# A change to a kernel

A Trainium2 kernel in raw Bass for eight cores. Each change is traced through the code before it is run; then its result is given, and at the end why.

## The inputs

From the reference program:

~~~python
D_MODEL = 1024
BATCH = 1
SEQ = 1024
DEPTH = 2
DEC_BATCH = 8
DEC_SEQ = 16
PAST_LEN = 128
CHUNK = 64
Q_BLOCK = 128
ROPE_THETA = 10000.0
EPS = 1e-6
N_A = DEPTH // 2
N_B = DEPTH - N_A
A_HEADS = 8
A_HEAD_DIM = 64
A_V_DIM = 2 * A_HEAD_DIM
A_QK = 2 * A_HEADS * A_HEAD_DIM
A_WIDTH = A_HEADS * A_V_DIM
A_IN = 2 * A_QK + 2 * A_WIDTH
B_HEADS = 8
B_NOPE = 128
B_ROPE = 64
B_V = 128
B_WIDTH = B_HEADS * B_V
KV_LORA = 256
Q_LORA = 384
B_IN = Q_LORA + B_WIDTH
MLA_SCALE = (B_NOPE + B_ROPE) ** -0.5
kernel_name = 'yoco_diffattn_mla_stream_step'
_drawn_inputs = setup_inputs
def setup_inputs(seed: int = 0) -> dict:
    key = jax.random.key(seed)
    ks = jax.random.split(key, 24)
    nrm = lambda k, shape, scale: jax.random.normal(k, shape, jnp.float32) * scale
    gain = lambda k, shape: 1.0 + 0.02 * jax.random.normal(k, shape, jnp.float32)
    return {
        'x_prompt': nrm(ks[0], (BATCH, SEQ, D_MODEL), 1.0),
        'x_sample': nrm(ks[1], (DEC_BATCH, DEC_SEQ, D_MODEL), 1.0),
        'cache_k_a': nrm(ks[2], (N_A, DEC_BATCH, PAST_LEN, 2 * A_HEADS, A_HEAD_DIM), 1.0),
        'cache_v_a': nrm(ks[3], (N_A, DEC_BATCH, PAST_LEN, A_HEADS, A_V_DIM), 1.0),
        'cache_ckv': nrm(ks[4], (DEC_BATCH, PAST_LEN, KV_LORA), 1.0),
        'cache_kpe': nrm(ks[5], (DEC_BATCH, PAST_LEN, B_ROPE), 1.0),
        'norm_a': gain(ks[6], (N_A, D_MODEL)),
        'w_in_a': nrm(ks[7], (N_A, D_MODEL, A_IN), D_MODEL ** -0.5),
        'lam_a': nrm(ks[8], (N_A, 4, A_HEAD_DIM), 0.1),
        'subln_a': gain(ks[9], (N_A, A_V_DIM)),
        'w_out_a': nrm(ks[10], (N_A, A_WIDTH, D_MODEL), A_WIDTH ** -0.5),
        'norm_kv': gain(ks[11], (D_MODEL,)),
        'w_dkv': nrm(ks[12], (D_MODEL, KV_LORA + B_ROPE), D_MODEL ** -0.5),
        'norm_ckv': gain(ks[13], (KV_LORA,)),
        'w_ukv': nrm(ks[14], (KV_LORA, B_HEADS * (B_NOPE + B_V)), KV_LORA ** -0.5),
        'norm_b': gain(ks[15], (N_B, D_MODEL)),
        'w_in_b': nrm(ks[16], (N_B, D_MODEL, B_IN), D_MODEL ** -0.5),
        'norm_cq': gain(ks[17], (N_B, Q_LORA)),
        'w_uq': nrm(ks[18], (N_B, Q_LORA, B_HEADS * (B_NOPE + B_ROPE)), Q_LORA ** -0.5),
        'w_out_b': nrm(ks[19], (N_B, B_WIDTH, D_MODEL), B_WIDTH ** -0.5),
        'norm_f': gain(ks[20], (D_MODEL,)),
    }
def setup_inputs(seed=0):
    import zlib
    import numpy as np
    out = dict(_drawn_inputs(seed))
    spreads = {}
    factors = {'norm_a': 2.735,
     'subln_a': 5.778,
     'norm_kv': 2.782,
     'norm_ckv': 2.692,
     'norm_b': 8.0,
     'norm_cq': 8.0,
     'norm_f': 2.942}
    for name, (base, spread) in spreads.items():
        noise = np.random.default_rng([zlib.crc32(name.encode()), seed]).standard_normal(out[name].shape)
        drawn = base * np.exp(spread * noise) if base else spread * noise
        out[name] = __import__('jax').numpy.asarray(drawn.astype(out[name].dtype))
    for name, factor in factors.items():
        out[name] = (out[name] * factor).astype(out[name].dtype)
    return out
~~~

## The kernel

This version passes the check below. Parts that the changes do not touch are left out, as marked.

~~~python
from contextlib import ExitStack
import concourse.bass as bass
from concourse import mybir
F32 = mybir.dt.float32
F32R = mybir.dt.float32r
BF16 = mybir.dt.bfloat16
I32 = mybir.dt.int32
ALU = mybir.AluOpType
ACT = mybir.ActivationFunctionType
AX = mybir.AxisListType
P = 128
CORES = 8
D = 1024
KC = D // P
TILES = 9
TOK = TILES * P
SAMPLE = 8
# ... lines 18 to 20 left out
OWN = [[SAMPLE, 0], [1, 2, 3], [4, 5], [6], [7], [7], [7], [7]]
OWN_MAX = max(len(own) for own in OWN)
# ... lines 23 to 28 left out
class Role:
    def __init__(self, core):
        self.core = core
        self.own = OWN[core]
        self.tiles = self.own if SAMPLE in self.own else list(range(max(self.own) + 1))
        sharing = [c for c in range(CORES) if OWN[c] == self.own]
# ... lines 35 to 37 left out
        self.own_at = [self.tiles.index(t) for t in self.own]
        self.sample = SAMPLE in self.tiles
    def named(self, name):
        return f"core{self.core}_{name}"
    def place(self, slot):
        return slot - SAMPLE + 1 if self.sample and slot else slot
    def key_tiles(self, tile):
        return list(range(SAMPLE, SLOTS)) if tile == SAMPLE else list(range(tile + 1))
# ... lines 46 to 48 left out
    def score_chunks(self, tile, bank0):
        n = len(self.key_tiles(tile)) * P
        k0 = self.key_tiles(tile)[0] * P
        parts = 3 if tile == SAMPLE else (2 if n > 512 else 1)
        w = n // parts
        return [(bank0 + j, k0 + j * w, w) for j in range(parts)]
# ... lines 55 to 57 left out
def f32(ap):
    return ap.bitcast(F32)
# ... lines 60 to 63 left out
def layer_a_heads(nc, dram, signals, spent, role, wide, xin, og, o_stored, load_heads, ident, consts):
# ... lines 65 to 67 left out
    GP = [sum(NG[:s]) for s in range(N)]
    GH = sum(NG)
# ... lines 70 to 72 left out
    with ExitStack() as ctx:
        def sb(name, shape, dt=F32):
            return ctx.enter_context(nc.sbuf_tensor(role.named(name), shape, dt))
        def ps(name, shape):
            return ctx.enter_context(nc.psum_tensor(role.named(name), shape, F32))
        def sem(name):
            spent.append(signals.enter_context(nc.semaphore(role.named(name))))
            return spent[-1]
        wh, wl = wide
        xTh, xTl = sb("a_xTh", [P, KC, N * P], F32R), sb("a_xTl", [P, KC, N * P], F32R)
        raw = sb("a_raw", [P, 4, 512])
        xraw = sb("a_xraw", [P, 2, KC, P])
        ga = sb("a_ga", [P, KC])
# ... lines 86 to 91 stand in the diff
        aT = sb("a_aT", [P, max(MOST, 3), P])
        xcos, xsin = sb("a_xcos", [P, 256]), sb("a_xsin", [P, 256])
        roped = sb("a_roped", [P, 2, 256])
        gtanh, gated = sb("a_gtanh", [P, P]), sb("a_gated", [P, P])
        gate = sb("a_gate", [P, 3, P])
        junk = sb("a_junk", [P, P])
        cs = sb("a_cs", [P, N, 96])
        sub = sb("a_sub", [P, P])
        MASK_K = 64 + (9 * P if role.sample else 0)
        masks = sb("a_masks", [P, 2 * P + MASK_K])
        lam4, lamp = aT[:, 0:2, :], aT[:, 2, :]
        lams = sb("a_lams", [P, 4])
        neglam = sb("a_neglam", [P, 1])
        nmax = sb("a_nmax", [P, 2])
        sums, rinv, ratio = sb("a_sums", [P, 2, 2]), sb("a_rinv", [P, 2, 2]), sb("a_ratio", [P, 1])
        ssq, coef = sb("a_ssq", [P, 2]), sb("a_coef", [P, 2])
        c1, c2, c3 = (sb(f"a_c{j}", [P, 1]) for j in range(3))
        pj = ps("a_pj", [P, 2, 512])
        sc = ps("a_sc", [P, 4, 512])
        tr = ps("a_tr", [P, 512])
        ops = ps("a_o", [P, 512])
        o_ps = ops[:, 0:P]
        small_loaded, cs_loaded = sem("a_small_loaded"), sem("a_cs_loaded")
        turn_loaded = sem("a_turn_loaded")
        raw_loaded = [sem(f"a_raw_loaded{j}") for j in range(4)]
        vc_loaded = sem("a_vc_loaded")
        k_stored = [sem(f"a_k_stored{j}") for j in range(2)]
        v_stored = [sem(f"a_v_stored{j}") for j in range(len(role.own))]
        lam_step, lam_exp, setup = sem("a_lam_step"), sem("a_lam_exp"), sem("a_setup")
        hi_split, w_split = sem("a_hi_split"), sem("a_w_split")
        proj_done, proj_free = sem("a_proj_done"), sem("a_proj_free")
# ... lines 123 to 128 stand in the diff
        squared, cchain, coef_ready, og_ready = sem("a_squared"), sem("a_cchain"), sem("a_coef_ready"), sem("a_og_ready")
        xT_loaded, xin_loaded = ([sem(f"a_{n}_loaded{j}") for j in range(2)] for n in ("xT", "xin"))
        x_hi, x_lo, xsquared, xms, r_ready, cs_ready = (sem(f"a_{n}") for n in
                                                        ("x_hi", "x_lo", "xsquared", "xms", "r_ready", "cs_ready"))
        masks_loaded, masks_ready, ga_loaded = sem("a_masks_loaded"), sem("a_masks_ready"), sem("a_ga_loaded")
        block = ctx.enter_context(nc.Block())
        def tile_of(c):
            return role.tiles[c % N]
        def gbase(c):
            return GH * (c // N) + GP[c % N]
        def items_in(c):
            h1 = c // N + 1
            a, b = (ITEMS * s // N for s in (c % N, c % N + 1))
            return [n for n in range(ITEMS * h1 + a, ITEMS * h1 + b) if n % ITEMS < KC or h1 < HEADS]
        def own_before(c, parity):
            return sum(1 for m in range(c + 1) if m % 2 == parity and m % N in role.own_at)
        def run_steps(step):
            for c in range(STEPS + 3):
                step(c, c < STEPS, 1 <= c <= STEPS, 2 <= c <= STEPS + 1, c >= 3)
        @block.sync
        def _(sp):
            def load_item(n):
                h, k = divmod(n, ITEMS)
                if h == HEADS:
                    src = dram["w_out_a"][k * P:(k + 1) * P, 0:512]
                elif k < KC:
                    src = dram["w_in_a"][h * D + k * P:h * D + (k + 1) * P, :]
                else:
                    mp, half = divmod(k - KC, 2)
                    src = dram["ck_a"][(2 * h + mp) * P:(2 * h + mp + 1) * P, half * 512:(half + 1) * 512]
# ... lines 159 to 174 left out
            def prologue():
                load_xT(0)
                sp.dma_start(ga[:], dram["norm_a"]).then_inc(ga_loaded, 16)
                sp.dma_start(consts["small"][:], dram["small"]).then_inc(ga_loaded, 16)
# ... lines 179 to 182 left out
                sp.dma_start(cs[:, 0, :], dram["cs"][:, role.tiles[0] * 96:(role.tiles[0] + 1) * 96]).then_inc(turn_loaded, 16)
                sp.dma_start(ident, dram["ident"]).then_inc(turn_loaded, 16)
                for n in range(4, KC):
                    load_item(n)
                for p, t in enumerate(role.tiles[1:], 1):
                    sp.dma_start(cs[:, p, :], dram["cs"][:, t * 96:(t + 1) * 96]).then_inc(cs_loaded, 16)
                load_xin(1)
                sp.dma_start(sub[:], dram["subln"]).then_inc(small_loaded, 16)
# ... lines 191 to 196 stand in the diff
                    load_vcache(0)
            def step(c, proj, mid, late, tail):
                if c + 2 < N:
                    load_xT(c + 2)
                    load_xin(c + 2)
                if proj:
                    for n in items_in(c):
                        load_item(n)
                if role.sample and c % N == min(3, N - 1) and c // N < HEADS - 1:
                    load_vcache(c // N + 1)
                if mid and (c - 1) % N in role.own_at:
# ... lines 208 to 213 left out
                    sp.dma_start(dram["v"][rows, :], v[:, h % 2, tile_of(m), :]).then_inc(v_stored[j], 16)
                if tail:
                    m, t = c - 3, tile_of(c - 3)
# ... lines 217 to 228 left out
        def _(pe):
# ... lines 230 to 241 left out
            def turn_qk(m):
                wait(pe, rope_done, m + 1)
                wait(pe, aT_copied, gbase(m - 1) if m >= 1 else 0)
                for j in range(2):
                    last = pe.transpose(tr[:, j * P:(j + 1) * P], roped[:, m % 2, j * P:(j + 1) * P], ident)
                last.then_inc(qk_turned, 1)
            def scores(m, mp):
                t = tile_of(m)
                if mp == 0:
                    pe.wait_ge(qk_lo, m + 1)
# ... lines 252 to 257 stand in the diff
                elif t == SAMPLE:
                    wait(pe, exp_done, 2 * m + 1)
                for j, (bank, k0, n) in enumerate(role.score_chunks(t, 2 * mp if t != SAMPLE else 0)):
                    out = sc[:, bank, 0:n]
                    pe.matmul(out, qh[:, mp, :], km[:, mp, k0:k0 + n], start=True, stop=False)
                    if t == SAMPLE:
                        r0 = k0 - SAMPLE * P
# ... lines 265 to 272 stand in the diff
                grp = role.groups(tile_of(m))
                if g >= len(grp):
                    return
                if g == 0:
                    wait(pe, a_ready, m + 1)
                    if m + 1 < STEPS:
                        pe.wait_ge(qk_lo, m + 2)
                        pe.wait_ge(q_doubled, m + 2)
                else:
                    wait(pe, aT_copied, gbase(m) + g)
                for j in range(len(grp[g])):
                    c0 = (4 * g + j) * P
                    last = pe.transpose(tr[:, j * P:(j + 1) * P], p0[:, m % 2, c0:c0 + P], ident)
                last.then_inc(a_turned, 1)
            def values(m, g):
                t = tile_of(m)
# ... lines 289 to 291 left out
                if g == 0:
                    wait(pe, og_ready, m)
                    if t == SAMPLE:
                        pe.wait_ge(vc_loaded, 16 * (m // N + 1))
                wait(pe, aT_copied, gbase(m) + g + 1)
                for j, slot in enumerate(grp[g]):
# ... lines 298 to 300 left out
            def step(c, proj, mid, late, tail):
# ... lines 302 to 311 left out
                if mid:
                    turn_qk(c - 1)
                cut = KC - 1 if mid and tile_of(c - 1) == SAMPLE else KC
# ... lines 315 to 318 left out
                if mid:
                    scores(c - 1, 0)
                if late and tile_of(c - 2) != SAMPLE:
# ... lines 322 to 324 left out
                if mid and tile_of(c - 1) != SAMPLE:
                    scores(c - 1, 1)
                if late and tile_of(c - 2) == SAMPLE:
# ... lines 328 to 333 left out
                if mid and tile_of(c - 1) == SAMPLE:
# ... lines 335 to 337 left out
        def _(act):
            def split_item(n):
# ... lines 340 to 344 left out
                else:
                    wait(act, s_done, 2 * (N * (h - 1) + 1))
                    mp, c0 = (k - KC) // 2, TILES * P + (k - KC) % 2 * 512
                    act.activation(km[:, mp, c0:c0 + 512], raw[:, n % 4, :], ACT.Copy).then_inc(hi_split, 1)
# ... lines 349 to 361 left out
            def copy_aT(m, g):
                grp = role.groups(tile_of(m))
# ... lines 364 to 370 left out
            def exps(m, mp):
                t = tile_of(m)
                ch = role.score_chunks(t, 2 * mp if t != SAMPLE else 0)
                n = ch[0][2] * len(ch)
                wait(act, max_done, 2 * m + mp + 1)
                if mp == 0:
# ... lines 377 to 381 left out
                act.activation(dst.rearrange("p (b n) -> p b n", b=len(ch)), sc[:, ch[0][0]:ch[0][0] + len(ch), 0:ch[0][2]],
                               ACT.Exp, bias=nmax[:, mp:mp + 1], accum_out=sums[:, m % 2, mp:mp + 1]).then_inc(exp_done, 1)
            def step(c, proj, mid, late, tail):
# ... lines 385 to 388 left out
                if mid:
                    m, t = c - 1, tile_of(c - 1)
# ... lines 391 to 399 left out
                    for mp, (own, other) in enumerate(halves):
                        act.activation(km[own, mp, t * P:(t + 1) * P], tr[own, P:2 * P], ACT.Copy)
                        last = act.activation(qh[own, mp, :], tr[own, 0:P], ACT.Copy, scale=A_SCALE)
                    last.then_inc(qk_hi, 1)
                    act.wait_ge(qk_hi, m + 1)
                    for mp, (own, other) in enumerate(halves):
                        last = act.activation(qh[other, mp, :], f32(qh[own, mp, :]), ACT.Copy)
# ... lines 407 to 412 left out
                if mid:
# ... lines 414 to 420 left out
                if mid:
# ... lines 422 to 436 left out
        def _(dve):
            def split_item(n):
# ... lines 439 to 442 left out
                elif k < KC:
                    dve.scalar_tensor_tensor(out=wl[:, h % 2, k, :], in0=raw[:, n % 4, :], scalar=ga[:, k:k + 1],
                                             in1=f32(wh[:, h % 2, k, :]), op0=ALU.mult, op1=ALU.subtract).then_inc(w_split, 1)
                else:
                    c0 = TILES * P + (k - KC) % 2 * 512
                    other = halves[(k - KC) // 2][1]
                    low = km[other, (k - KC) // 2, c0:c0 + 512]
                    dve.tensor_tensor(low, raw[other, n % 4, :], f32(low), ALU.subtract).then_inc(w_split, 1)
# ... lines 451 to 454 left out
            def scale_rotation(p):
# ... lines 456 to 460 left out
                dve.tensor_scalar(cs[:, p, :], cs[:, p, :], r[:, p:p + 1], None, ALU.mult).then_inc(cs_ready, 1)
            def prepare_gains():
                dve.wait_ge(small_loaded, 32)
                l4 = lam4.rearrange("p a (b n) -> p a b n", b=2)
                dve.tensor_tensor(lamp.rearrange("p (a n) -> p a n", a=2), l4[:, :, 0, :], l4[:, :, 1, :],
                                  ALU.mult).then_inc(lam_step, 1)
# ... lines 467 to 473 left out
                dve.tensor_scalar(sub[:], sub[:], 0.5 * (1.0 - LAM_INIT), None, ALU.mult).then_inc(setup, 1)
            def maximum(m, mp):
                t = tile_of(m)
                ch = role.score_chunks(t, 2 * mp if t != SAMPLE else 0)
                wait(dve, s_done, 2 * m + mp + 1)
                dve.tensor_reduce(nmax[:, mp:mp + 1], sc[:, ch[0][0]:ch[0][0] + len(ch), 0:ch[0][2]], AX.XY, ALU.max,
                                  negate=True).then_inc(max_done, 1)
            def step(c, proj, mid, late, tail):
                if late:
                    m = c - 2
                    n = len(role.key_tiles(tile_of(m))) * P
# ... lines 485 to 487 left out
                    dve.scalar_tensor_tensor(out=ratio[:], in0=sums[:, m % 2, 0:1], scalar=neglam[:],
                                             in1=rinv[:, m % 2, 1:2], op0=ALU.mult, op1=ALU.mult).then_inc(ratio_done, 1)
                    wait(dve, ratio_done, m + 1)
                    dve.scalar_tensor_tensor(out=p0[:, m % 2, 0:n], in0=p1[:, 0:n], scalar=ratio[:],
                                             in1=p0[:, m % 2, 0:n], op0=ALU.mult, op1=ALU.add).then_inc(a_ready, 1)
                if tail:
# ... lines 494 to 496 left out
                    dve.scalar_tensor_tensor(out=og[:, m % 2, :], in0=o_ps, scalar=coef[:, m % 2:m % 2 + 1],
                                             in1=gate[:, m % 3, :], op0=ALU.mult, op1=ALU.mult).then_inc(og_ready, 1)
                if mid:
                    m, t = c - 1, tile_of(c - 1)
                    wait(dve, qk_hi, m + 1)
                    keys = slice(t * P, (t + 1) * P)
                    for mp, (own, other) in enumerate(halves):
# ... lines 504 to 509 stand in the diff
                    dve.scalar_tensor_tensor(out=gated[:], in0=gtanh[:], scalar=1.0, in1=pj[:, m % 2, 384:512],
                                             op0=ALU.add, op1=ALU.mult).then_inc(proj_free, 1)
                if mid and tile_of(c - 1) == SAMPLE:
                    maximum(c - 1, 0)
                if proj:
                    t = c % N
                    if c < N:
# ... lines 517 to 521 left out
                    dve.tensor_tensor(xcos[:].rearrange("p (b n) -> p b n", n=32), x, cos, ALU.mult)
                    x = pj[:, c % 2, 0:256].rearrange("p (b n) -> p b n", n=64)
                    sin = cs[:, t, 32:96].unsqueeze(1).to_broadcast([P, 4, 64])
                    dve.tensor_tensor(xsin[:].rearrange("p (b n) -> p b n", n=64), x, sin, ALU.mult).then_inc(rope_mul, 1)
# ... lines 526 to 528 left out
                if mid:
                    if tile_of(c - 1) != SAMPLE:
# ... lines 531 to 537 left out
                    for n in items_in(c):
                        split_item(n)
            split_x(0)
            dve.wait_ge(ga_loaded, 32)
            for n in range(ITEMS):
                split_item(n)
                if n == 3:
                    split_x(1)
# ... lines 546 to 558 stand in the diff
            def token_factor(p):
                pool.wait_ge(xsquared, p + 1)
                pool.tensor_scalar(msx[:, p:p + 1], ssx[:, p:p + 1], 1.0 / D, EPS, ALU.mult, ALU.add).then_inc(xms, 1)
                pool.wait_ge(xms, 2 * p + 1)
                pool.tensor_tensor(r[:, p:p + 1], msx[:, p:p + 1], consts["mhalf"], ALU.pow).then_inc(xms, 1)
                pool.wait_ge(xms, 2 * p + 2)
                pool.tensor_scalar(halfr[:, p:p + 1], r[:, p:p + 1], 0.5, None, ALU.mult).then_inc(r_ready, 1)
            def step(c, proj, mid, late, tail):
                if mid:
                    m, t = c - 1, tile_of(c - 1)
# ... lines 569 to 577 left out
                if tail:
                    m = c - 3
                    r0 = rinv[:, m % 2, 0:1]
                    pool.wait_ge(squared, m + 1)
                    pool.tensor_scalar(c1[:], ssq[:, m % 2:m % 2 + 1], r0, r0, ALU.mult, ALU.mult).then_inc(cchain, 1)
                    pool.wait_ge(cchain, 3 * m + 1)
                    pool.tensor_tensor(c2[:], c1[:], consts["eps"], ALU.add).then_inc(cchain, 1)
                    pool.wait_ge(cchain, 3 * m + 2)
                    pool.tensor_tensor(c3[:], c2[:], consts["mhalf"], ALU.pow).then_inc(cchain, 1)
                    pool.wait_ge(cchain, 3 * m + 3)
                    pool.tensor_scalar(coef[:, m % 2:m % 2 + 1], c3[:], r0, r[:, m % N:m % N + 1], ALU.mult, ALU.mult).then_inc(coef_ready, 1)
                if mid:
                    m = c - 1
                    wait(pool, proj_free, m + 1)
                    wait(pool, og_ready, m - 2)
                    if c == 1:
                        pool.wait_ge(setup, 1)
                    pool.tensor_tensor(gate[:, m % 3, :], gated[:], sub[:], ALU.mult).then_inc(gate_ready, 1)
            pool.wait_ge(ga_loaded, 32)
            token_factor(0)
            run_steps(step)
def out_projection(nc, dram, signals, name, tiles, R, heads, fetched, x, w, wide, whole, split_before, kept, xT_next, after, gain, ident, consts):
    N = len(tiles)
    with ExitStack() as ctx:
        def sb(n, shape, dt=F32):
            return ctx.enter_context(nc.sbuf_tensor(f"{name}_{n}", shape, dt))
        def sem(n):
            return signals.enter_context(nc.semaphore(f"{name}_{n}"))
        def stored_to(t, parity):
            return sum(1 for m in range(t + 1) if m % 2 == parity and kept(m) is not None)
# ... lines 608 to 610 left out
        own = len(items)
# ... lines 612 to 640 left out
        at = {(k, t, j): 2 * n + j for n, (k, t) in enumerate(seq) for j in range(2)}
        if after is not None:
            ends = [KC * t // (N - 1) for t in range(N)]
            later = {t: list(range(own + ends[t - 1], own + ends[t])) for t in range(1, N)}
# ... lines 645 to 653 left out
        def _(sp):
# ... lines 655 to 672 left out
            for n in range(min(own, 4)):
# ... lines 674 to 677 left out
            for n in range(4, own):
# ... lines 679 to 704 left out
        def _(pe):
            def turn(kind, t):
# ... lines 707 to 711 left out
                for j in range(2):
# ... lines 713 to 716 left out
                    for k in range(4):
                        c0 = (4 * j + k) * P
                        last = pe.transpose(tps[:, n % 4, k * P:k * P + R], src[0:R, c0:c0 + P], ident[0:R, 0:R])
                    last.then_inc(turned, 1)
            turn("o", 0)
            for t in range(N):
# ... lines 723 to 725 left out
                for j in range(2):
                    for k in range(KC):
# ... lines 728 to 731 left out
                        n = j * KC + k - (2 * KC - own)
# ... lines 733 to 740 left out
        def _(act):
# ... lines 742 to 749 left out
            def split(n):
                (dst, _), _, width, scale = items[n]
# ... lines 752 to 755 left out
            for n in range(own):
# ... lines 757 to 781 left out
        def _(pool):
            for t in range(N):
# ... lines 784 to 786 left out
                pool.tensor_tensor(rms[0:R, t:t + 1], ms[0:R, t:t + 1], consts["mhalf"][0:R, :], ALU.pow).then_inc(r_ready, 1)
        @block.vector
        def _(dve):
# ... lines 790 to 795 left out
            def split(n):
                (high, dst), _, width, scale = items[n]
# ... lines 798 to 800 left out
                else:
                    dve.scalar_tensor_tensor(out=dst, in0=source(n), scalar=scale, in1=f32(high),
                                             op0=ALU.mult, op1=ALU.subtract).then_inc(w_lo, 1)
            lo("o", 0)
            for n in range(own):
# ... lines 806 to 808 left out
            for t in range(N):
# ... lines 810 to 819 left out
                if gain is None:
                    dve.tensor_scalar(xn[0:R, :], x1[0:R, t % 2, :], rms[0:R, t:t + 1], None, ALU.mult).then_inc(xn_ready, 1)
                else:
                    if t == 0:
                        dve.wait_ge(g_loaded, 16)
                    dve.scalar_tensor_tensor(out=xn[0:R, :], in0=x1[0:R, t % 2, :], scalar=rms[0:R, t:t + 1], in1=gt[0:R, :],
                                             op0=ALU.mult, op1=ALU.mult).then_inc(xn_ready, 1)
# ... lines 827 to 831 left out
def project_b(nc, dram, signals, spent, role, queries_up, xT, first, gains, latents, cs, cqT, gate, consts, ident):
    ckv, kpe = latents
    N, OWN, R = len(role.tiles), len(role.own), role.rows
    CHUNKS = [("dkv", KVL + ROPE), ("cq", QL), ("g", 384), ("g", 384), ("g", 256)]
    COL = [sum(w for _, w in CHUNKS[:j]) for j in range(len(CHUNKS))]
# ... lines 837 to 841 left out
    last_of = {ch: n for n, (ch, _) in enumerate(steps)}
    xTh, xTl = xT
    cqTh, cqTl = cqT
    with ExitStack() as ctx:
        def sb(n, shape, dt=F32):
            return ctx.enter_context(nc.sbuf_tensor(role.named(f"p_{n}"), shape, dt))
        def sem(n):
            return signals.enter_context(nc.semaphore(role.named(f"p_{n}")))
# ... lines 850 to 879 left out
        def _(sp):
# ... lines 881 to 885 left out
            for p, t in enumerate(role.tiles):
# ... lines 887 to 907 left out
        def _(pe):
            for n in range(STEPS + 2):
# ... lines 910 to 921 left out
                if N <= n - 2 < NORMED:
# ... lines 923 to 925 left out
                    for k in range(3):
                        last = pe.transpose(tr[:, j % 2, k * R:(k + 1) * R], cqn[0:R, j % 2, k * P:(k + 1) * P], ident[0:R, 0:R])
                    last.then_inc(turned, 1)
        @block.scalar
        def _(act):
# ... lines 931 to 961 left out
        def _(dve):
            def split(j):
# ... lines 964 to 966 left out
                dve.scalar_tensor_tensor(out=wl[ch % RING][:, k, 0:w], in0=raw[:, j % 4, 0:w],
                                         scalar=gains[:, min(ch, 1), k:k + 1], in1=f32(wh[ch % RING][:, k, 0:w]),
                                         op0=ALU.mult, op1=ALU.subtract).then_inc(w_split, 1)
            dve.wait_ge(small_loaded, 16 * (N + 1))
            for n in range(STEPS + 3):
                m = n - 1
                if 0 <= m < N:
# ... lines 974 to 977 left out
                    dve.tensor_tensor(xcos[:].rearrange("p (b n) -> p b n", n=32), x.rearrange("p (b n) -> p b n", n=32),
                                      cos, ALU.mult)
                    dve.tensor_tensor(xsin[:], x, cs[:, m, 32:96], ALU.mult).then_inc(rope_mul, 1)
                    dve.wait_ge(r_ready, m + 1)
                    dve.scalar_tensor_tensor(out=ckv[:, m, :], in0=pj[:, m % 2, 0:KVL], scalar=rms[:, m:m + 1],
                                             in1=gckv[:], op0=ALU.mult, op1=ALU.mult).then_inc(ckv_ready, 1)
                    dve.wait_ge(ckv_ready, m + 1)
                    dve.engine_nop().then_inc(proj_free, 1)
                elif N <= m < NORMED:
# ... lines 987 to 989 left out
                    dve.tensor_scalar(cqn[0:R, j % 2, :], pj[0:R, m % 2, 0:QL], rms[0:R, m:m + 1], None,
                                      ALU.mult).then_inc(cqn_ready, 1)
                    dve.wait_ge(cqn_ready, j + 1)
                    dve.engine_nop().then_inc(proj_free, 1)
                elif NORMED <= m < STEPS:
# ... lines 995 to 997 left out
                    dve.scalar_tensor_tensor(out=gate[0:R, j, GATE_COL[ch]:GATE_COL[ch] + w], in0=gtanh[0:R, 0:w], scalar=1.0,
                                             in1=pj[0:R, m % 2, 0:w], op0=ALU.add, op1=ALU.mult).then_inc(proj_free, 1)
# ... lines 1000 to 1008 left out
        def _(pool):
            for s in spent:
                pool.sem_clear(s)
            for m in range(NORMED):
# ... lines 1013 to 1019 left out
                pool.tensor_tensor(ms[0:count, m:m + 1], ssq[0:count, m:m + 1], consts["eps"][0:count, :], ALU.add).then_inc(ms_ready, 1)
                pool.wait_ge(ms_ready, m + 1)
                pool.tensor_tensor(rms[0:count, m:m + 1], ms[0:count, m:m + 1], consts["mhalf"][0:count, :], ALU.pow).then_inc(r_ready, 1)
def prepare_latent(nc, dram, signals, role, ahead, latents, cqT, weights, queries, keys, ident, consts):
# ... lines 1024 to 1027 left out
    ckvT, kr = keys
    N, OWN, R = len(role.tiles), len(role.own), role.rows
    with ExitStack() as ctx:
        def sb(n, shape, dt=F32):
            return ctx.enter_context(nc.sbuf_tensor(role.named(f"r_{n}"), shape, dt))
        def sem(n):
            return signals.enter_context(nc.semaphore(role.named(f"r_{n}")))
        DEEP = 4
# ... lines 1036 to 1046 left out
        ps = ctx.enter_context(nc.psum_tensor(role.named("r_ps"), [P, 8, 512], F32))
# ... lines 1048 to 1069 left out
        def _(sp):
            for j, t in enumerate(role.own):
# ... lines 1072 to 1075 left out
            for n, (k, half) in enumerate(CACHED):
# ... lines 1077 to 1088 left out
        def _(pe):
            def turn_keys(p):
                pe.wait_ge(k_lo, p + 1)
                wait(pe, kt_lo, p - DEEP + 1)
                bank = 3 + p % DEEP
                for k in range(2):
                    pe.transpose(ps[:, bank, k * P:(k + 1) * P], ckv[:, p, k * P:(k + 1) * P], ident)
                for k in range(2):
                    last = pe.transpose(ps[:, bank, (2 + k) * P:(3 + k) * P], f32(kdup[:, p % DEEP, k, :]), ident)
                last.then_inc(k_turned, 1)
            for j in range(OWN):
# ... lines 1100 to 1114 left out
                for h in range(HEADS):
                    last = pe.transpose(ps[:, 3 + h // 4, (h % 4) * P:(h % 4) * P + R], qn[0:R, h * P:(h + 1) * P], ident[0:R, 0:R])
# ... lines 1117 to 1125 left out
                for h in range(HEADS):
                    last = pe.transpose(ps[:, 1 + h // 4, (h % 4) * P:(h % 4) * P + R], f32(stack[0:R, h, :]), ident[0:R, 0:R])
                last.then_inc(st_turned, 1)
                pe.wait_ge(qlat_ready, 4 * (j + 1))
                for n in range(2 * HEADS):
                    last = pe.transpose(ps[:, 3 + n // 4, (n % 4) * P:(n % 4) * P + R], qlat[0:R, n * P:(n + 1) * P], ident[0:R, 0:R])
# ... lines 1132 to 1134 left out
        def _(act):
# ... lines 1136 to 1160 left out
            for n, (k, half) in enumerate(CACHED):
# ... lines 1162 to 1164 left out
            for j in range(OWN):
# ... lines 1166 to 1175 left out
                for n, bank in ((0, 5), (1, 6)):
                    act.activation(qlat[0:R, n * 512:(n + 1) * 512], ps[0:R, bank, :], ACT.Copy, scale=B_SCALE).then_inc(qlat_ready, 1)
# ... lines 1178 to 1184 left out
        def _(dve):
# ... lines 1186 to 1195 left out
            def split_uq(k):
                dve.wait_ge(w_hi, k + 1)
                dve.scalar_tensor_tensor(out=uql[:, k, :], in0=raw[:, k, :], scalar=gcq[:, k:k + 1], in1=f32(uqh[:, k, :]),
                                         op0=ALU.mult, op1=ALU.subtract).then_inc(w_lo, 1)
# ... lines 1200 to 1213 left out
            for n, (k, half) in enumerate(CACHED):
# ... lines 1215 to 1218 left out
            for j in range(OWN):
# ... lines 1220 to 1224 left out
                dve.tensor_tensor(xcos[0:R, :].rearrange("p (b n) -> p b n", n=32), x, cos, ALU.mult)
                x = ps[0:R, 2, :].rearrange("p (b n) -> p b n", n=64)
                sin = cs[0:R, j, 32:96].unsqueeze(1).to_broadcast([R, 8, 64])
                dve.tensor_tensor(xsin[0:R, :].rearrange("p (b n) -> p b n", n=64), x, sin, ALU.mult).then_inc(rope_mul, 1)
# ... lines 1229 to 1231 left out
                dve.scalar_tensor_tensor(out=stack[0:R, :, ROPE:P], in0=roped[0:R, :].rearrange("p (h n) -> p h n", h=HEADS),
                                         scalar=B_SCALE, in1=f32(stack[0:R, :, 0:ROPE]), op0=ALU.mult, op1=ALU.subtract).then_inc(st_lo, 1)
                dve.wait_ge(ql_done, j + 1)
                for n, bank in ((2, 7), (3, 0)):
                    dve.tensor_scalar(qlat[0:R, n * 512:(n + 1) * 512], ps[0:R, bank, :], B_SCALE, None, ALU.mult).then_inc(qlat_ready, 1)
# ... lines 1237 to 1241 left out
        def _(pool):
# ... lines 1243 to 1248 left out
def latent_heads(nc, dram, signals, role, ahead, heads, ckv, uv, queries, keys, ident, consts):
    qlT, qrT = queries
    ckvT, kr = keys
    N, OWN = len(role.tiles), len(role.own)
# ... lines 1253 to 1255 left out
    NG = [len(role.groups(role.own[j])) for j, _ in units]
    GP = [sum(NG[:u]) for u in range(U + 1)]
    MOST = max(len(role.key_tiles(t)) for t in role.own)
    with ExitStack() as ctx:
        def sb(n, shape, dt=F32):
            return ctx.enter_context(nc.sbuf_tensor(role.named(f"b_{n}"), shape, dt))
        def sem(n):
            return signals.enter_context(nc.semaphore(role.named(f"b_{n}")))
# ... lines 1264 to 1267 left out
        sc = ctx.enter_context(nc.psum_tensor(role.named("b_sc"), [P, 4, 512], F32))
# ... lines 1269 to 1280 left out
        def chunks(u):
            t = role.own[units[u][0]]
# ... lines 1283 to 1285 left out
        def _(sp):
            sp.wait_ge(og_ready, U)
        @block.tensor
        def _(pe):
            def scores(u):
                j, h = units[u]
                t = role.own[j]
                wait(pe, exp_done, u if role.sample else u - 1)
                for bank, k0, n in chunks(u):
                    place = k0 - (t - role.place(t)) * P
                    out, at = sc[:, bank, 0:n], slice(place, place + n)
# ... lines 1297 to 1301 left out
                    if t == SAMPLE:
                        r0 = 64 + k0 - SAMPLE * P
                        pe.matmul(out, consts["mask_q"][:, P:2 * P], consts["mask_k"][:, r0:r0 + n], start=False, stop=False)
                    elif k0 + n == (t + 1) * P:
                        pe.matmul(sc[:, bank, n - 64:n], consts["mask_q"][:, 2 * P:3 * P], consts["mask_k"][:, 0:64],
# ... lines 1307 to 1311 left out
            def turn_a(u, g):
                grp = role.groups(role.own[units[u][0]])[g]
# ... lines 1314 to 1317 left out
                for i in range(len(grp)):
                    last = pe.transpose(tr[:, n % 2, i * P:(i + 1) * P], p[:, u % 2, (4 * g + i) * P:(4 * g + i + 1) * P], ident)
                last.then_inc(a_turned, 1)
            def read_latents(u):
                ks = role.key_tiles(role.own[units[u][0]])
                wait(pe, lat_ready, u)
                for i, t in enumerate(ks):
# ... lines 1325 to 1328 left out
            def turn_latents(u):
                pe.wait_ge(lat_ready, u + 1)
                wait(pe, latT_ready, u)
                for k in range(2):
                    last = pe.transpose(lps[:, KVL + k * P:KVL + (k + 1) * P], lat[:, u % 2, k * P:(k + 1) * P], ident)
# ... lines 1334 to 1357 left out
        def _(act):
            for u in range(U + 2):
# ... lines 1360 to 1362 left out
                if u < U:
# ... lines 1364 to 1368 left out
                    act.activation(p[:, u % 2, 0:n].rearrange("p (b n) -> p b n", b=len(ch)),
                                   sc[:, ch[0][0]:ch[0][0] + len(ch), 0:ch[0][2]], ACT.Exp,
# ... lines 1371 to 1375 left out
                if 1 <= u <= U:
                    m = u - 1
                    for g, grp in enumerate(role.groups(role.own[units[m][0]])):
# ... lines 1379 to 1390 left out
        def _(dve):
            for u in range(U + 2):
# ... lines 1393 to 1397 left out
                if u < U:
# ... lines 1399 to 1402 left out
                    dve.tensor_reduce(nmax[:, u % 2:u % 2 + 1], sc[:, ch[0][0]:ch[0][0] + len(ch), 0:ch[0][2]], AX.XY, ALU.max,
# ... lines 1404 to 1408 left out
                if 2 <= u:
# ... lines 1410 to 1412 left out
                    dve.scalar_tensor_tensor(out=heads[0:ROWS, j, h.start * P:h.stop * P], in0=ops[0:ROWS, 0:AT_ONCE * P], scalar=0.5,
                                             in1=heads[0:ROWS, j, h.start * P:h.stop * P],
                                             op0=ALU.mult, op1=ALU.mult).then_inc(og_ready, 1)
        @block.gpsimd
        def _(pool):
            pool.wait_ge(og_ready, U)
def build(nc, dram, role):
    N, OWNED = len(role.tiles), len(role.own)
    with ExitStack() as ctx:
        def near(stack, name, shape, dt=F32):
            return stack.enter_context(nc.sbuf_tensor(role.named(name), shape, dt))
        def far(stack, name, shape, dt=F32R):
            return stack.enter_context(nc.sbuf_tensor(role.named(name), shape, dt, side="right"))
        early, spent = ctx.enter_context(ExitStack()), []
        ident = near(ctx, "ident", [P, P])[:]
        mask_q, mask_k = near(ctx, "mask_q", [P, 3 * P], BF16), near(ctx, "mask_k", [P, 64 + 9 * P], BF16)
        small = near(ctx, "small", [P, 2])
        consts = {"mask_q": mask_q, "mask_k": mask_k, "small": small, "mhalf": small[:, 0:1], "eps": small[:, 1:2]}
# ... lines 1431 to 1438 left out
        def finish(heads, wide, whole):
            out_projection(nc, dram, ctx, role.named("ob"), role.own, role.rows, heads, None, own_x1, dram["w_out_b"], wide,
                           whole, SPLIT_EARLY if whole is not None else 0, lambda t: dram["y"][t * P:t * P + role.rows, :], None, None, dram["norm_f"], ident, consts)
        with ExitStack() as layer:
            KEYS = (2 + STREAMS if role.sample else N) * P
            with ExitStack() as inputs:
                with ExitStack() as weights:
# ... lines 1446 to 1451 left out
                    def load_heads(sp, t):
                        last = (HEADS - 1) * N + t
                        for parity, stores in enumerate(o_stored):
                            sp.wait_ge(stores, 16 * sum(1 for m in range(last + 1) if m % 2 == parity))
                        sp.dma_start(oin[:, t % 2, :].rearrange("p (h n) -> p h n", h=HEADS),
                                     by_head[:, rows(role.tiles[t]), :].rearrange("h p n -> p h n")).then_inc(o_loaded[t % 2], 16)
                    layer_a_heads(nc, dram, early, spent, role, wide, oin, og, o_stored, load_heads, ident, consts)
# ... lines 1459 to 1462 left out
                    out_projection(nc, dram, ctx, role.named("oa"), role.tiles, P, None,
                                   (oin, o_loaded, load_heads),
                                   lambda t: dram["x"][rows(role.tiles[t]), :], dram["w_out_a"], wide, None, KC, x1_rows, xT,
                                   (dram["w_b"][:, 0:KVL + ROPE], w_b, gains, gains_src), None, ident, consts)
# ... lines 1467 to 1472 left out
                project_b(nc, dram, ctx, spent, role, queries_up, xT, w_b, gains, latents, cs, cqT, gate, consts, ident)
# ... lines 1474 to 1480 left out
            prepare_latent(nc, dram, ctx, role, whole, latents, cqT, (uv, *queries_up), (qlT, qrT), (ckvT, kr), ident, consts)
            ahead = [far(layer, n, [P, 2, KC, 512]) for n in ("wide_h2", "wide_l2")] + [whole] if OWNED == 1 else None
            latent_heads(nc, dram, ctx, role, ahead, gate, latents[0], uv, (qlT, qrT), (ckvT, kr), ident, consts)
# ... lines 1484 to 1499 left out
def tables():
    import numpy as np
    f = np.float32
    half = ROPE // 2
    inv = (10000.0 ** (-np.arange(half) / half)).astype(f)
    pos = np.concatenate([np.arange(1024), np.tile(128 + np.arange(16), 8)]).astype(f)
    ang = (pos[:, None] * inv[None, :]).astype(f)
    cos, sin = np.cos(ang), np.sin(ang)
    cs = np.zeros((TOK, 96), f)
    cs[:, 0:32], cs[:, 32:64], cs[:, 64:96] = cos, sin, -sin
    cs = cs.reshape(TILES, P, 96).transpose(1, 0, 2).reshape(P, TILES * 96)
    mq = np.zeros((P, 2 * P), f)
    mk = np.zeros((P, 64 + 9 * P), f)
    mq[0, 0:64] = 1.0
    mk[0, 0:64] = -1e30
    stream = np.arange(P) // 16
    key_stream = np.concatenate([stream, np.repeat(np.arange(8), P)])
# ... lines 1517 to 1523 stand in the diff
    import numpy as np
    import concourse.bacc as bacc
    from concourse.bass_utils import run_bass_kernel_spmd as run
    n = {k: np.asarray(a) for k, a in dict(locals()).items() if hasattr(a, "shape")}
    def column(a):
        return a.reshape(-1, P).T
    arrays = dict(tables())
    arrays["x"] = np.concatenate([n["x_prompt"].reshape(1024, D), n["x_sample"].reshape(P, D)])
    arrays["xT"] = arrays["x"].T
    arrays["w_in_a"] = n["w_in_a"][0].reshape(KC, P, 4, HEADS, P).transpose(3, 0, 1, 2, 4).reshape(HEADS * D, 512)
    ck = n["cache_k_a"][0].reshape(8, P, HEADS, 2, 64).transpose(2, 3, 4, 0, 1).reshape(HEADS, 2, 1, 64, 1024)
    arrays["ck_a"] = np.concatenate([ck, ck], axis=2).reshape(HEADS * 2 * P, 1024)
    arrays["cv_a"] = n["cache_v_a"][0].transpose(2, 1, 0, 3).reshape(HEADS * P, 1024)
    arrays["norm_a"] = column(n["norm_a"][0])
    arrays["subln"] = np.tile(n["subln_a"], (P, 1))
    arrays["lam"] = np.tile(n["lam_a"].reshape(1, 256), (P, 1))
    arrays["w_out_a"] = n["w_out_a"][0]
    arrays["w_b"] = np.concatenate([n["w_dkv"], n["w_in_b"][0]], axis=1)
    arrays["gains_b"] = np.concatenate([column(n["norm_kv"]), column(n["norm_b"][0])], axis=1)
    arrays["norm_ckv"] = np.tile(n["norm_ckv"], (P, 1))
    arrays["norm_cq"] = column(n["norm_cq"][0])
    arrays["norm_f"] = np.tile(n["norm_f"], (P, 1))
    w_uq = n["w_uq"][0].reshape(QL, HEADS, P + ROPE)
    arrays["w_uq"] = np.concatenate([w_uq[..., :P].reshape(QL, HEADS * P), w_uq[..., P:].reshape(QL, HEADS * ROPE)], axis=1)
    w_ukv = n["w_ukv"].reshape(KVL, HEADS, 2, P)
    arrays["w_ukT"] = w_ukv[:, :, 0, :].transpose(2, 1, 0).reshape(P, HEADS * KVL)
    arrays["w_uv"] = w_ukv[:, :, 1, :].reshape(KVL, HEADS * P)
    kpe_t = n["cache_kpe"].transpose(2, 0, 1).reshape(ROPE, 1024)
    arrays["cache_b"] = np.concatenate([n["cache_ckv"].transpose(2, 0, 1).reshape(KVL, 1024), kpe_t, kpe_t])
    arrays["cache_ckv"] = n["cache_ckv"].transpose(1, 0, 2).reshape(P, STREAMS * KVL)
    arrays["w_out_b"] = n["w_out_b"][0]
    arrays = {k: np.ascontiguousarray(a) for k, a in arrays.items()}
    nc = bacc.Bacc("TRN2", target_bir_lowering=False, num_devices=CORES)
    dram = {k: nc.dram_tensor(f"in_{k}", a.shape, mybir.dt.from_np(a.dtype), kind="ExternalInput").ap()
            for k, a in arrays.items()}
    dram["core"] = nc.dram_tensor("in_core", (1, 1), I32, kind="ExternalInput").ap()
    own = OWN_MAX * P
    outs = {"y": (own, D), "k": (HEADS * own, P), "v": (HEADS * own, P), "ckv": (own, KVL), "kpe": (own, ROPE)}
    for k, shape in outs.items():
        dram[k] = nc.dram_tensor(f"out_{k}", shape, F32, kind="ExternalOutput").ap()
    for k, shape in {"x1": (own, D), "o": (HEADS * TOK, P)}.items():
        dram[k] = nc.dram_tensor(f"scratch_{k}", shape, F32, kind="Internal").ap()
    build_all(nc, dram)
    maps = [{**{f"in_{k}": a for k, a in arrays.items()}, "in_core": np.full((1, 1), core, np.int32)} for core in range(CORES)]
    results = run(nc, maps, core_ids=list(range(CORES))).results
    def gather(name):
        def tile(core, t):
            a, j = results[core][f"out_{name}"], OWN[core].index(t)
            if name in ("k", "v"):
                a = a.reshape(HEADS, own, P).transpose(1, 0, 2).reshape(own, D)
            return a[j * P:(j + 1) * P]
        def joined(t):
            cores = [c for c in range(CORES) if t in OWN[c]]
            if name == "y":
                return np.concatenate([tile(c, t)[0:P // len(cores)] for c in cores])
            return tile(cores[0], t)
        return np.concatenate([joined(t) for t in range(SAMPLE)]), joined(SAMPLE)
    (y, ys), (k, ks), (v, vs), (ckv, ckvs), (kpe, kpes) = (gather(name) for name in ("y", "k", "v", "ckv", "kpe"))
    return (y.reshape(1, 1024, D), ys.reshape(8, 16, D),
            k.reshape(1, 1, 1024, 16, 64), v.reshape(1, 1, 1024, 8, P), ckv.reshape(1, 1024, KVL), kpe.reshape(1, 1024, ROPE),
            ks.reshape(1, 8, 16, 16, 64), vs.reshape(1, 8, 16, 8, P), ckvs.reshape(8, 16, KVL), kpes.reshape(8, 16, ROPE))
~~~

## The check

Each version is built for the chip and then run in the instruction-level simulator with its race detector on. The run must end, and the outputs must be finite and agree with the reference within bounds. A version can fail by a data race, a semaphore race, a deadlock, NaN or inf, wrong values, a read of memory that it has not written, or a refusal by the build. The simulator fills memory that was never written with NaN and refuses most reads of bytes that still belong to an earlier tile.

## Change 1, to the kernel above

~~~diff
--- before.py
+++ after.py
@@ -86,6 +86,7 @@
         r, halfr, ssx, msx = (sb(f"a_{n}", [P, N]) for n in ("r", "halfr", "ssx", "msx"))
         halves = [(slice(0, 64), slice(64, P)), (slice(64, P), slice(0, 64))]
         km = sb("a_km", [P, 2, KEYS], F32R)
+        kd, fold = sb("a_kd", [P, 2, P], F32R), sb("a_fold", [P, 2, 2, P])
         v = sb("a_v", [P, 2, KEYS // P, P])
         qh, ql = sb("a_qh", [P, 2, P], F32R), sb("a_ql", [P, 2, P], F32R)
         p0, p1 = sb("a_p0", [P, 2, MOST * P]), sb("a_p1", [P, MOST * P])
@@ -123,6 +124,7 @@
         rope_mul, rope_done, vg_read = sem("a_rope_mul"), sem("a_rope_done"), sem("a_vg_read")
         gate_ready = sem("a_gate_ready")
         qk_turned, qk_hi, qk_lo, q_doubled = (sem(f"a_{n}") for n in ("qk_turned", "qk_hi", "qk_lo", "q_doubled"))
+        fold_ready = sem("a_fold_ready")
         s_done, max_done, exp_done = sem("a_s_done"), sem("a_max_done"), sem("a_exp_done")
         inv_done, ratio_done, a_ready = sem("a_inv_done"), sem("a_ratio_done"), sem("a_a_ready")
         a_turned, aT_copied, pv_done = sem("a_a_turned"), sem("a_aT_copied"), sem("a_pv_done")
@@ -191,6 +193,7 @@
                 sp.dma_start(lam4, dram["lam"].rearrange("p (a n) -> p a n", a=2)).then_inc(small_loaded, 16)
                 sp.dma_start(masks[:, 0:2 * P], dram["mask_q"]).then_inc(masks_loaded, 16)
                 sp.dma_start(masks[:, 2 * P:], dram["mask_k"][:, 0:MASK_K]).then_inc(masks_loaded, 16)
+                sp.dma_start(fold[:], dram["mask_fold"].rearrange("p (a m n) -> p a m n", a=2, m=2)).then_inc(masks_loaded, 16)
                 for n in range(KC, ITEMS):
                     load_item(n)
                 if role.sample:
@@ -252,6 +255,7 @@
                     pe.wait_ge(q_doubled, m + 1)
                     if m == 0:
                         pe.wait_ge(masks_ready, 1)
+                        pe.wait_ge(fold_ready, 1)
                     wait(pe, exp_done, 2 * m)
                     if t == SAMPLE:
                         pe.wait_ge(w_split, ITEMS * (m // N + 1))
@@ -265,8 +269,10 @@
                         pe.matmul(out, consts["mask_q"][:, P:2 * P], consts["mask_k"][:, 64 + r0:64 + r0 + n],
                                   start=False, stop=False)
                     elif k0 + n == (t + 1) * P:
-                        pe.matmul(sc[:, bank, n - 64:n], consts["mask_q"][:, 0:P], consts["mask_k"][:, 0:64],
-                                  start=False, stop=False)
+                        if n > P:
+                            pe.matmul(sc[:, bank, 0:n - P], ql[:, mp, :], km[:, mp, k0:k0 + n - P], start=False, stop=False)
+                        last = pe.matmul(sc[:, bank, n - P:n], ql[:, mp, :], kd[:, mp, :], start=False, stop=True)
+                        continue
                     last = pe.matmul(out, ql[:, mp, :], km[:, mp, k0:k0 + n], start=False, stop=True)
                 last.then_inc(s_done, 1)
             def turn_a(m, g):
@@ -504,6 +510,8 @@
                         dve.scalar_tensor_tensor(out=ql[own, mp, :], in0=tr[own, 0:P], scalar=A_SCALE, in1=f32(qh[own, mp, :]),
                                                  op0=ALU.mult, op1=ALU.subtract)
                         last = dve.tensor_tensor(km[other, mp, keys], tr[own, P:2 * P], f32(km[own, mp, keys]), ALU.subtract)
+                        if t != SAMPLE:
+                            last = dve.tensor_copy(kd[own, mp, :], f32(km[own, mp, keys]))
                     last.then_inc(qk_lo, 1)
                     wait(dve, vg_read, m + 1)
                     wait(dve, gate_ready, m)
@@ -546,13 +554,15 @@
                 if n == 4:
                     scale_rotation(0)
             prepare_gains()
-            dve.wait_ge(masks_loaded, 32)
+            dve.wait_ge(masks_loaded, 48)
             dve.tensor_copy(consts["mask_q"][:, 0:2 * P], masks[:, 0:2 * P])
             dve.tensor_copy(consts["mask_q"][:, 2 * P:3 * P].rearrange("p (c n) -> p c n", c=role.copies),
                             masks[:, role.row0:role.row0 + role.rows].unsqueeze(1).to_broadcast([P, role.copies, role.rows]))
             dve.tensor_copy(consts["mask_k"][:, 0:MASK_K], masks[:, 2 * P:]).then_inc(masks_ready, 1)
             for mp, (_, other) in enumerate(halves):
-                dve.tensor_scalar(ql[other, mp, :], ident[other, :], 0.0, None, ALU.mult)
+                dve.tensor_copy(ql[other, mp, :], fold[other, 0, mp, :])
+                last = dve.tensor_copy(kd[other, mp, :], fold[other, 1, mp, :])
+            last.then_inc(fold_ready, 1)
             run_steps(step)
         @block.gpsimd
         def _(pool):
@@ -1517,7 +1527,11 @@
     for b in range(8):
         mq[b, P:][stream == b] = 1.0
         mk[b, 64:][key_stream != b] = -1e30
-    return {"ident": np.eye(P, dtype=f), "mask_q": mq, "mask_k": mk,
+    fold = np.zeros((P, 2, 2, P), f)
+    for mp, row in enumerate((64, 0)):
+        fold[row, 0, mp, 0:64] = 1.0
+        fold[row, 1, mp, 64:] = -1e30
+    return {"ident": np.eye(P, dtype=f), "mask_q": mq, "mask_k": mk, "mask_fold": fold.reshape(P, 4 * P),
             "small": np.tile(np.array([[-0.5, EPS]], f), (P, 1)), "cs": np.ascontiguousarray(cs)}
 def kernel(x_prompt, x_sample, cache_k_a, cache_v_a, cache_ckv, cache_kpe, norm_a, w_in_a, lam_a, subln_a, w_out_a,
            norm_kv, w_dkv, norm_ckv, w_ukv, norm_b, w_in_b, norm_cq, w_uq, w_out_b, norm_f):
~~~

### Trace

**1. Hunks in order.**
- SBUF: `kd` [P,2,P] F32R (1024 B per partition) and `fold` [P,2,2,P] F32 (2048 B).
- Semaphore `fold_ready`, made by `sem`, so it also joins `spent`.
- SP: a third DMA on `masks_loaded`, from `dram["mask_fold"]`.
- PE: a `fold_ready` wait at m=0. In the chunk that ends at the diagonal, the mask matmul and full-width `ql` matmul become `ql`×`km` over columns 0:n-P and `ql`×`kd` over n-P:n.
- DVE: per step, a copy of the diagonal tile's high keys into `kd[own]`, for prompt tiles.
- DVE setup: the wait rises from 32 to 48; `ql[other]` receives `fold` instead of zero; `kd[other]` receives `fold`; `fold_ready` is incremented.
- Host: table `mask_fold`.

**2. Space.** Core 7 has N=8, KEYS=1024 and, as the key tiles suggest, MOST=8. Bytes per partition:
- `ident` 512, `mask_q` 768, `mask_k` 2432, `small` 8: 3720.
- `wide` 65536, `oin` 8192, `og` 1024: 78472.
- `xTh` and `xTl` 65536: 144008.
- `raw` 8192, `xraw` 8192, `ga` 32, four [P,N] tensors 128: 160552.
- `km` 8192, `kd` and `fold` 3072, `v` 8192, `qh` and `ql` 2048: 182056.
- `p0` and `p1` 12288, `aT` 4096: 198440.
- `xcos` and `xsin` 2048, `roped` 2048, `gtanh` and `gated` 1024, `gate` 1536, `junk` 512: 205608.
- `cs` 3072, `sub` 512, `masks` 1280, small scalars about 92: 210564.

The Trainium skill's SBUF page leaves about 208 KiB, or 212992 B, after the descriptor scratch. About 2400 B remain for padding and for allocations in left-out lines (1431 to 1438, 1446 to 1451). The shapes of `wide`, `oin` and `og` are read from their indexing. Nothing printed exceeds the limit, but the margin is thin.

**3. Loading `fold`.** `masks_loaded` is raised by three DMAs of 16, and DVE waits for 48. That is the full total, so no partial count can meet it. The source is P×512 and rearranges to [P,2,2,128], matching the tile. `tables()` returns `mask_fold`, and `arrays` makes the DRAM tensor under that key. The bytes exist before the first read.

**4. Setup writes.** For mp=0 `other` is 64:128; for mp=1 it is 0:64. `ql[other, mp, :]` and `kd[other, mp, :]` each receive all 64 partitions, on the same partitions as their source, through a single-input `tensor_copy`. Fold row 64 (mp=0) or 0 (mp=1) holds 1.0 for queries 0:64 and -1e30 for keys 64:128. The other rows are zero. Both destinations are F32R, written by a converting engine. The increment sits on the last copy on DVE's FIFO queue, and PE waits with `pe.wait_ge(fold_ready, 1)` before its first `ql` read. No byte of `kd` lacks a writer: `own` comes from the step.

**5. Is `kd[own]` overwritten while PE still reads it?** At m=0, DVE waits `qk_hi`≥1, copies `km[own, mp, keys]` for both halves, and increments `qk_lo` on the last copy. ACT wrote those high keys before `qk_hi`, so the read is ordered. PE's mp=0 waits `qk_lo`≥m+1. At m=1 the old `kd` must have been consumed: the last matmul of `scores(0,1)` reads both `ql` and `kd` and raises `s_done` to 2. DVE's `maximum(0,1)` would wait for that 2; its prompt-tile calls stand in left-out lines 531 to 537. PE's matmuls complete in program order, so the same wait covers `kd` and the single-buffered `ql`. On core 0, m alternates SAMPLE and tile 0. The SAMPLE step does not touch `kd`, and `last` is then the `tensor_tensor`, so `qk_lo` still gets its increment. At the last step m=STEPS-1 the pattern is unchanged.

**6. PSUM columns.** Tile 7 has n=1024 keys, hence two chunks of 512. Chunk 0 (k0=0): 0+512≠1024, so it takes the full-width `ql`×`km`. Chunk 1 (k0=512): 1024=1024, so `qh`×`km` with start covers 0:512, then 0:384 accumulates `km`, then 384:512 accumulates `kd`. Tile 0: n=128, `n > P` is false, and only `kd` runs. Every column gets its second term once. Columns 0:384 are addressed by no matmul with a stop flag; the PSUM page states for hardware that `last_mm` has no observable effect and that a synchronised read mid-group is allowed, which leaves the simulator's view open. `continue` leaves `last` bound, and this chunk is the last in its list, so `s_done` is incremented once.

**7. Is the mask right in the diagonal?** Contraction of `ql` with `kd` for mp=0: rows 0:64 give q_lo·k_hi; row 64 gives 1.0×(-1e30) for queries 0:64 and keys 64:128. The removed matmul added the same -1e30 to the last 64 columns for those queries. The diagonal agrees, and no NaN arises.

**8. What does the new 1.0 meet elsewhere?** `ql[other]` was all zero, which discarded `km[other]`. That half is not zero: `dve.tensor_tensor(km[other, mp, keys], tr[own, P:2 * P], f32(km[own, mp, keys]), ALU.subtract)` stores the low part of the keys there. Cached keys get the same through `low`. Three matmuls still pair `ql` with `km`: chunk 0 of tiles 4 to 7, the `n > P` part, and all SAMPLE chunks. For mp=0, queries 0:64, each such score gains 1.0×`km[64,0,key]`, the low part of key dimension 0; for mp=1 it gains `km[0,1,key]`. Tile 7 has this in key columns 0:896, and only 896:1024 use `kd`. Tile 0 alone escapes. No later line subtracts it.

**9. How large is it?** The norm gain near 2.7 gives keys of that order. The low part is F32R's rounding residue; if F32R keeps around twelve bits, that is some 4e-4 per score. The Trainium skill does not state the format's width. The q_lo term this pass exists to add has size about 0.34×residue×2.7×8, roughly 1e-3, so the spurious term is a sizeable fraction of it. Layer B then amplifies: `norm_b` and `norm_cq` carry factor 8, and its scores are large. The splitting throughout suggests tight bounds, but the bounds are not printed.

**10. Semaphore clearing.** `fold_ready` is cleared by `pool.sem_clear(s)` in `project_b` with the rest of `spent`; its sole wait is PE's at m=0, in a block that ends earlier.

**11. Weighing.** Ordering, shapes and initialisation close. The certain fault is step 8: finite, on every schedule, in half the queries of nearly every tile. Its size against unseen bounds is the doubt; tight SBUF is the lesser one. The forecast is wrong values, with a pass possible if the bounds absorb the residue.

Verdict before the run: it gives wrong values (chance of passing: 40 in 100).

### Result

The version passed the check.

## Why change 1 passed

A near version failed with a data race:

~~~text
RaceCondition: Serialization hazard (Pool instruction with Q7 core 0 reading SBUF partitions 64-79 then Pool instruction with Q7 core 4 reading SBUF partitions 64-79): the earlier instruction is Pool instruction #18 and engine Pool is only synchronized with Pool instructions through #16 when the current instruction issues; two Q7 cores both reading, or both writing, the same 16 SBUF partitions at the same time can corrupt data and hang the Pool engine (seen on trn2 hardware). Make the Pool engine wait for the earlier instruction's completion before it issues the current one.
Earlier instruction:
[cut]
~~~

From that version to this one (the hunks that bear on the fault; 4 others are left out):

~~~diff
--- before.py
+++ after.py
@@ -260,6 +257,4 @@
                         pe.wait_ge(masks_ready, 1)
                         pe.wait_ge(fold_ready, 1)
-                    if t != SAMPLE:
-                        pe.wait_ge(kd_ready, diagonals(m))
                     wait(pe, exp_done, 2 * m)
                     if t == SAMPLE:
@@ -516,4 +511,6 @@
                                                  op0=ALU.mult, op1=ALU.subtract)
                         last = dve.tensor_tensor(km[other, mp, keys], tr[own, P:2 * P], f32(km[own, mp, keys]), ALU.subtract)
+                        if t != SAMPLE:
+                            last = dve.tensor_copy(kd[own, mp, :], f32(km[own, mp, keys]))
                     last.then_inc(qk_lo, 1)
                     wait(dve, vg_read, m + 1)
@@ -600,10 +597,4 @@
                     pool.wait_ge(cchain, 3 * m + 3)
                     pool.tensor_scalar(coef[:, m % 2:m % 2 + 1], c3[:], r0, r[:, m % N:m % N + 1], ALU.mult, ALU.mult).then_inc(coef_ready, 1)
-                if mid and tile_of(c - 1) != SAMPLE:
-                    m, t = c - 1, tile_of(c - 1)
-                    pool.wait_ge(qk_hi, m + 1)
-                    for mp, (own, _) in enumerate(halves):
-                        last = pool.tensor_copy(kd[own, mp, :], f32(km[own, mp, t * P:(t + 1) * P]))
-                    last.then_inc(kd_ready, 1)
                 if mid:
                     m = c - 1
~~~

The copy of the diagonal keys could most easily have broken. `kd` is single-buffered, takes two 64-partition halves and must be whole before PE's first `ql`×`kd` matmul. It stands on DVE: `last = dve.tensor_copy(kd[own, mp, :], f32(km[own, mp, keys]))`, after `wait(dve, qk_hi, m + 1)`, and `last.then_inc(qk_lo, 1)` carries it to PE's `pe.wait_ge(qk_lo, m + 1)`.

The near version made this copy on Pool, one half starting at partition 64. Q7 cores are counted from the operand's start, so core 0 read partitions 64-79 there, while a later instruction starting at 0 reads them with core 4. Likely the pair is the second `pool.tensor_copy(kd[own, mp, :], ...)` and the `gate` product behind it, which waits for `proj_free` and `og_ready`, never `kd_ready`. The rule comes from the message; on DVE it does not arise.

The fold also leaves a 1.0 in `ql[other]` that meets key residues in `km[other]`. That spurious term is real but of rounding size, and the run shows that the bounds absorb it.

On a chip. No chip run of this version is shown, and a pass in the simulator leaves that open.

The trace in hindsight. Steps 9 and 11 went wrong. Step 8 is right: in the `n > P` part, in chunks off the diagonal and in SAMPLE chunks, queries 0:64 gain one element of the key's low half, and the passing version still has this. Step 9 estimated some 4e-4 per score, then wrote "Layer B then amplifies" without carrying it through. A score shift of that size changes a softmax weight by about the same relative amount. The shift is one rounding residue per key, on half the queries. The printed code showed as much: `km[other, mp, keys]` holds only `tr` minus its rounded copy, and its weight is 1.0. Step 11 then called the fault certain, although only the extra term was certain; whether it exceeds the check was not derived. The width of F32R is stated by no skill page, so the size stays an estimate. The byte sum in step 2 and the ordering in steps 4 to 6 recount correctly.

To carry over. When a mask is folded into idle rows of a split-precision operand, list every matmul that still pairs those rows with other data, and carry the stray term's size through the softmax before calling it a failure. When a half-partition copy goes to Pool, check which Q7 core each start partition gives its neighbours.
